# A change to a kernel

A Trainium2 kernel in raw Bass. Each change is traced through the code before it is run; then its result is given, and at the end why.

## The inputs

From the reference program:

~~~python
D_MODEL = 1024
BATCH = 1
SEQ = 2048
DEPTH = 1
D_MIX = D_MODEL
D_RET = D_MIX // 2
D_POOL = D_MIX - D_RET
RET_HEADS = 8
RET_HEAD_DIM = D_RET // RET_HEADS
RET_CHUNK = 128
ROPE_BASE = 10000.0
POOL_WINDOWS = (2, 4, 8, 16)
POOL_GROUPS = len(POOL_WINDOWS)
POOL_GROUP_DIM = D_POOL // POOL_GROUPS
D_IN_PROJ = 4 * D_RET + D_POOL
N_EXPERTS = 32
TOP_K = 4
D_EXPERT = D_MODEL
SWIGLU_LIMIT = 7.0
SWIGLU_ALPHA = 1.702
PLE_DIM = 256
NORM_EPS = 1e-5
GN_EPS = 1e-5
D_MIX_2 = D_MODEL
ATTN_WIDTH = D_MIX_2 // 2
SSM_WIDTH = D_MIX_2 - ATTN_WIDTH
QK_NOPE_DIM = 128
QK_ROPE_DIM = 64
V_HEAD_DIM = 128
N_ATTN_HEADS = ATTN_WIDTH // V_HEAD_DIM
Q_RANK = D_MODEL // 4
KV_RANK = D_MODEL // 8
ROPE_THETA = 10000.0
Q_BLOCK = 128
SSM_GROUP_CH = 16
SSM_GROUPS = SSM_WIDTH // SSM_GROUP_CH
SSM_STATE = 64
DT_MIN = 1e-3
DT_MAX = 1e-1
EPS = 1e-6
SPLITS = (Q_RANK, KV_RANK, QK_ROPE_DIM, ATTN_WIDTH, SSM_WIDTH, SSM_WIDTH)
D_IN = sum(SPLITS)
_drawn_inputs = setup_inputs
def setup_inputs(seed=0):
    out = dict(first_inputs(seed))
    for name, value in second_inputs(seed + 1).items():
        if name != "x":
            out[name + "_2"] = value
    return out
def setup_inputs(seed=0):
    import zlib
    import numpy as np
    out = dict(_drawn_inputs(seed))
    spreads = {}
    factors = {'expert_b_gate_up': 4.244,
     'expert_b_down': 3.424,
     'norm_ple_w': 37.163,
     's5_lam_re_2': 200.0,
     'b_glu_2': 8.0,
     's5_lam_im_2': 30.176,
     's5_log_dt_2': 31.552,
     's5_b_re_2': 41.736,
     's5_b_im_2': 42.016,
     's5_c_re_2': 41.368,
     's5_c_im_2': 41.968}
    for name, (base, spread) in spreads.items():
        noise = np.random.default_rng([zlib.crc32(name.encode()), seed]).standard_normal(out[name].shape)
        drawn = base * np.exp(spread * noise) if base else spread * noise
        out[name] = __import__('jax').numpy.asarray(drawn.astype(out[name].dtype))
    for name, factor in factors.items():
        out[name] = (out[name] * factor).astype(out[name].dtype)
    return out
~~~

## The kernel

This version passes the check below. Parts that the changes do not touch are left out, as marked.

~~~python
from contextlib import ExitStack
import math
import numpy as np
import concourse.bass as bass
from concourse import mybir
F32 = mybir.dt.float32
I32 = mybir.dt.int32
U32 = mybir.dt.uint32
ALU = mybir.AluOpType
ACT = mybir.ActivationFunctionType
AX = mybir.AxisListType.X
P = 128
SEQ, D = 2048, 1024
TILES = SEQ // P
KD = D // P
BANK = 512
# ... lines 17 to 20 left out
PROJ = 4 * D_RET + 512
LOG_GAMMA = [math.log1p(-(2.0 ** (-5 - h))) for h in range(HEADS)]
NORM_EPS, GN_EPS = 1e-5, 1e-5
ROPE_HALF = 32
# ... lines 25 to 30 left out
E, TOPK, CAP = 32, 4, SEQ
# ... lines 32 to 37 left out
        self.eng, self.sem, self.base, self.n = eng, sem, 0, 0
    def start(self, base):
        self.base, self.n = base, 0
    def link(self, ins):
        self.n += 1
        ins.then_inc(self.sem, 1)
        self.eng.wait_ge(self.sem, self.base + self.n)
# ... lines 45 to 67 left out
def rsqrt(dve, ch, y, x, t, done=None):
# ... lines 69 to 89 left out
OUT_FIRST, OUT_LAST = 8, 16
# ... lines 91 to 94 left out
def mixer_phase(nc, I, S):
    with ExitStack() as ctx:
        sb = lambda name, shape, dt=F32: ctx.enter_context(nc.sbuf_tensor(name, shape, dt))
# ... lines 98 to 100 left out
        stage = sb("mixer_stage", [P, 5 * 1024])
        slots = [stage[:, n * 1024:(n + 1) * 1024] for n in range(SLOTS_IN)]
        HW = PROJ // 2
        raw_in = [stage[:, n * HW:(n + 1) * HW] for n in range(4)]
# ... lines 105 to 122 left out
        before = sb("before", [P, P])
# ... lines 124 to 135 left out
        sin = sb("sin", [P, TILES, ROPE_HALF])
        cos = sb("cos", [P, TILES, ROPE_HALF])
# ... lines 138 to 151 left out
        turns = rope_a
# ... lines 153 to 157 left out
        ang = sT[:, 4:8, :].rearrange("p a (t f) -> p (a t) f", f=ROPE_HALF)
# ... lines 159 to 184 left out
        TR = pb("TR", 2 * BANK)
# ... lines 186 to 199 left out
        ctx.enter_context(nc.allow_non_contiguous_dma(reason="small vectors, a word per partition"))
# ... lines 201 to 342 left out
            def body(t):
                pool.wait_ge(s["pos_done"], t + 1)
                pool.sem_inc(s["slots_seen"], 1)
                for k in range(TOPK):
                    pool.indirect_dma_start(
                        S["tok_list"], bass.IndirectOffsetOnAxis(ap=pos_cur[:, k:k + 1], axis=0),
                        tok_cur[:, :], None).then_inc(s["scattered"], 16)
# ... lines 350 to 650 left out
        def _(pe):
# ... lines 652 to 684 left out
            def project_out(part, n, half, c, skipped):
                out, first, j = TR[:, n * BANK:(n + 1) * BANK], 4 * (1 - part), OUT_FIRST + 4 * part + 2 * n
# ... lines 687 to 821 left out
STAGES = 5
# ... lines 823 to 826 left out
KP = 2
# ... lines 828 to 830 left out
def split_product(pe, out, high, low, short, w_high, w_low, ks, first, last):
    for k in ks:
        pe.matmul(out, high(k), w_high(k), start=(k == first), stop=False)
# ... lines 834 to 837 left out
def gate_rows(w_lo):
    return w_lo[:, 0:GU_CHUNKS, :, :].rearrange("p c k n -> p (c k n)").bitcast(F32).rearrange("p (k n) -> p k n", n=D)
def expert_phase(nc, I, S):
    with ExitStack() as ctx:
        sb = lambda name, shape, dt=F32: ctx.enter_context(nc.sbuf_tensor(name, shape, dt))
        pb = lambda name, w: ctx.enter_context(nc.psum_tensor(name, [P, w], F32))
# ... lines 844 to 850 stand in the diff
        ids = sb("ids", [P, 1], I32)
        rows = sb("rows", [P, D])
        x_hl = sb("x_hl", [P, KD, 2, P], F32R)
        x_hi, x_lo = (x_hl[:, :, n, :] for n in range(2))
        x_bf = sb("x_bf", [P, KD, P], BF16)
# ... lines 856 to 860 left out
        gate, up = (pre[:, :].rearrange("p (j two) -> p j two", two=2)[:, :, n] for n in range(2))
# ... lines 862 to 871 left out
        st_in = [sem(f"st_in{b}") for b in range(STAGES)]
        bg_in = [s[f"bg_in{c}"] for c in range(GU_CHUNKS)]
        ctx.enter_context(nc.allow_non_contiguous_dma(reason="a tile's token numbers, a word per partition"))
        s.update({f"st_in{b}": x for b, x in enumerate(st_in)})
        ctx.callback(clear_semaphores, nc, dict(s))
        s.update({n: S["keep"].enter_context(nc.semaphore(n)) for n in ("ids_in", "rows_in")})
# ... lines 878 to 881 left out
        def experts(eng, first, mid, last):
# ... lines 883 to 893 left out
            eng.sem_inc(s["tables_seen"], 1)
# ... lines 895 to 908 left out
        def _(sp):
            def load(m, e):
                c, ks, staged = place(m)
                name, col = ("expert_w_gate_up", c) if c < GU_CHUNKS else ("expert_w_down", c - GU_CHUNKS)
                w = I[name][0, bass.ds(e, 1), ks.start * P:ks.stop * P, col * BANK:(col + 1) * BANK].squeeze(0)
                sp.dma_start(staged, w.rearrange("(k p) n -> p k n", p=P)).then_inc(st_in[m % STAGES], 16)
            e = read(sp, "order", 0, E - 1)
            for m in range(N_UNITS):
                if m >= STAGES:
                    sp.wait_ge(s["lo_done"], m - STAGES + 1)
                load(m, e)
            with sp.Fori(1, E) as i:
                e = read(sp, "order", i, E - 1)
                for m in range(N_UNITS):
                    sp.wait_ge(s["lo_done"], i * N_UNITS + (m - STAGES + 1))
                    load(m, e)
            for k in range(KD):
# ... lines 926 to 931 stand in the diff
            make_identity(pool, ch, ident[:, :], s["ident_ready"])
            pool.wait_ge(S["scattered"], 16 * TOPK * TILES)
            pool.sem_inc(s["ids_seen"], 1)
            def gather(slot, g, n):
# ... lines 936 to 939 left out
                pool.sem_inc(s["rows_free"], 1)
                pool.wait_ge(s["ids_in"], g * 32 + 32)
                pool.sem_inc(s["ids_seen"], 1)
# ... lines 943 to 945 left out
                pool.sem_inc(s["ids_free"], 1)
# ... lines 947 to 950 left out
            def first(i, g):
# ... lines 952 to 959 left out
        def _(act):
# ... lines 961 to 969 left out
            def high(e, m):
                c, ks, staged = place(m)
                act.wait_ge(st_in[m % STAGES], (e * (N_UNITS // STAGES) + (m // STAGES + 1)) * 16)
                act.activation(w_hi[:, c, ks, :], staged, ACT.Copy).then_inc(s["hi_done"], 1)
            def tanh_of(g, c, n=P):
# ... lines 975 to 977 left out
                act.activation(act_of(c)[0:n], gate[0:n], ACT.Tanh, scale=ALPHA / 2).then_inc(s["tanh_ready"], 1)
# ... lines 979 to 994 left out
            def first(i, g):
# ... lines 996 to 1064 left out
            act.sem_inc(s["y_stored"], 16)
# ... lines 1066 to 1076 left out
            act.sem_inc(s["y_seen"], 1)
        @block.vector
        def _(dve):
            ch = Chain(dve, s["dve_chain"])
            dve.sem_inc(s["gu_taken"], 1)
            dve.sem_inc(s["y_taken"], 1)
            def low(e, m):
                c, ks, staged = place(m)
                dve.wait_ge(s["hi_done"], e * N_UNITS + (m + 1))
                dve.tensor_tensor(w_lo[:, c, ks, :], staged, w_hi[:, c, ks, :], ALU.subtract).then_inc(s["lo_done"], 1)
            def x_low(g):
                dve.wait_ge(s["x_hi_ready"], g + 1)
                dve.tensor_tensor(x_lo[:, :, :], TX[:, :].rearrange("p (k c) -> p k c", c=P), x_hi[:, :, :],
                                  ALU.subtract).then_inc(s["x_ready"], 1)
            def a_low(g, n, rows=P):
                ks = A_PARTS[n]
                dve.wait_ge(s["a_hi_ready"], g * 3 + (n + 1))
                dve.scalar_tensor_tensor(a_hl[:, ks, 1, 0:rows], turned(ks)[:, :, 0:rows], 0.5, a_hl[:, ks, 0, P - rows:P],
                                         ALU.mult, ALU.subtract).then_inc(s["a_ready"], 1)
            def gates(e, g, c, n=P):
# ... lines 1097 to 1108 left out
                dve.tensor_scalar(gate[0:n], gate[0:n], LIMIT, None, ALU.min).then_inc(s["gate_ready"], 1)
# ... lines 1110 to 1118 left out
                    dve.sem_inc(s["dve_chain"], EXPERT_LINKS - ch.n)
# ... lines 1120 to 1126 left out
            def first(i, g):
# ... lines 1128 to 1173 left out
            def tables():
# ... lines 1175 to 1194 left out
                dve.sem_inc(s["tables_ready"], 1)
# ... lines 1196 to 1199 left out
            shape = [P, TILES * TOPK, E]
# ... lines 1201 to 1219 left out
            def last(e, g, n):
                if n is None:
                    for c, work in enumerate((row_starts, experts_of_rows, rows_of_pairs)):
                        gates(e, g, c)
                        dve.sem_inc(s["low_free"], 1)
# ... lines 1225 to 1229 left out
                    dve.sem_inc(s["low_free"], 1)
# ... lines 1231 to 1271 left out
        def _(pe):
# ... lines 1273 to 1349 left out
            pe.sem_inc(s["xT_ps"], 1)
            pe.wait_ge(s["ident_ready"], 1)
            transpose_rows(0)
            experts(pe, lambda i, g: tile(i, g, new=True), lambda i, t, g: tile(i, g, HALF), lambda i, g, after: tile(i, g))
EXPERT_LINKS = 4 * GU_CHUNKS + 1
PLE = 256
Q_RANK, KV_RANK, ROPE_D, ATTN_W, SSM_W = 256, 128, 64, 512, 512
Z_COLS = Q_RANK + KV_RANK + ROPE_D + ATTN_W + 2 * SSM_W
Z_KV, Z_KR, Z_GA = Q_RANK, Q_RANK + KV_RANK, Q_RANK + KV_RANK + ROPE_D
# ... lines 1359 to 1364 stand in the diff
    ch.link(dve.tensor_scalar(total, total, 1.0 / count, eps, ALU.mult, ALU.add))
    rsqrt(dve, ch, y, total, t, done)
INV_RMS_LINKS = 12
def combine_phase(nc, I, S):
    with ExitStack() as ctx:
        sb = lambda name, shape, dt=F32: ctx.enter_context(nc.sbuf_tensor(name, shape, dt))
        pb = lambda name, w: ctx.enter_context(nc.psum_tensor(name, [P, w], F32))
        sem = lambda name: ctx.enter_context(nc.semaphore(name))
        w_gate = gate_rows(S["w_lo_gate"])
        w_ple = sb("w_ple", [P, PLE // P, D])
        w_hi = sb("w_in2_hi", [P, KD, Z_COLS], F32R)
        w_lo = sb("w_in2_lo", [P, KD, Z_COLS], BF16)
        gain_ple = sb("gain_ple", [P, KD])
        gain_pre = sb("gain_pre", [P, KD])
        gain_final = sb("gain_final", [P, D])
        ident = sb("ident3", [P, P])
        slots = [sb(f"slots{u}", [P, TOPK], I32) for u in range(2)]
        y_rows = S["w_lo_gate"][:, GU_CHUNKS:, :, :].rearrange("p c k n -> p (c k n)").bitcast(F32).rearrange("p (k n) -> p k n", n=D)
        h = sb("h", [P, 2, D])
        p_sb = sb("p_sb", [P, 2, PLE])
        hT = sb("hT", [P, KD, P])
        pT = sb("pT", [P, PLE // P, P])
# ... lines 1387 to 1427 stand in the diff
        @block.sync
        def _(sp):
            def load(t, par):
                sp.dma_start(h[:, par, :], h_t[bass.ds(t, 1)].squeeze(0)).then_inc(s["h_loaded"], 16)
                sp.dma_start(p_sb[:, par, :], p_t[bass.ds(t, 1)].squeeze(0)).then_inc(s["h_loaded"], 16)
            def store(t, par, has_next):
                sp.wait_ge(s["x2_done"], t + 1)
                sp.dma_start(x2_t[bass.ds(t, 1)].squeeze(0), h[:, par, :]).then_inc(s["x2_stored"], 16)
                if has_next:
                    sp.wait_ge(s["sumsq_2"], t + 1)
                    sp.wait_ge(s["x2T_ps"], t + 1)
                    sp.wait_ge(s["x2_stored"], t * 16 + 16)
                    load(t + 2, par)
                sp.wait_ge(s["z_sb"], (t + 1) * len(Z_CHUNKS))
                sp.wait_ge(s["z_normed"], t + 1)
                if not is_step(t, 0):
                    sp.wait_ge(s["z_stored"], t * 16)
                sp.dma_start(z_t[bass.ds(t, 1)].squeeze(0), z_sb[:, par, :]).then_inc(s["z_stored"], 16)
            load(0, 0)
            sp.dma_start(gain_ple[:, :], I["norm_ple_w"][0].rearrange("(k p) -> p k", p=P)).then_inc(s["gain_ple_in"], 16)
            sp.dma_start(gain_pre[:, :], I["pre_norm_g_2"][0].rearrange("(k p) -> p k", p=P)).then_inc(s["gains"], 16)
            sp.dma_start(gain_final[:, :], I["final_norm_w"].partition_broadcast(P)).then_inc(s["gains"], 16)
            for k in range(PLE // P):
# ... lines 1451 to 1461 stand in the diff
            for r, name in enumerate(("s5_b_re_2", "s5_b_im_2")):
                for d in range(2):
                    src = I[name][0, d].rearrange("(q g) p h -> q (g p) h", g=2).rearrange("q r h -> r q h")
                    sp.dma_start(b_raw[:, r, d * QS:(d + 1) * QS, :], src).then_inc(s["b_in"], 16)
            for t in (0, 1):
                store(t, t, True)
            with sp.Fori(1, TILES // 2 - 1) as i:
# ... lines 1469 to 1472 left out
            sp.wait_ge(s["x2_stored"], 16 * TILES)
            sp.wait_ge(s["z_stored"], 16 * TILES)
        @block.gpsimd
        def _(pool):
            ch = Chain(pool, s["pool_chain"])
            make_identity(pool, ch, ident[:, :], s["ident_ready"])
            def gather(t, par, has_prev):
                if has_prev:
                    pool.wait_ge(s["y_used"], t)
                    pool.sem_inc(s["y_seen"], 1)
                ch.link(pool.tensor_copy(slots[par][:, :], S["pos"][:, bass.ds(t * TOPK, TOPK)]))
                pool.sem_inc(s["y_seen"], 1)
# ... lines 1485 to 1488 left out
                pool.sem_inc(s["y_seen"], 1)
            gather(0, 0, False)
            gather(1, 1, True)
            base = ch.n
            with pool.Fori(1, TILES // 2) as i:
# ... lines 1494 to 1510 stand in the diff
                act.wait_ge(s["h2_done"], t + 1)
                act.activation(squares[:, :], h[:, par, :], ACT.Square, accum_out=ss_h[:, :]).then_inc(s["sumsq_h"], 1)
            def copy_hT(t):
                act.wait_ge(s["hT_ps"], t + 1)
                act.activation(hT[:, 0:4, :], TR[:, 0:BANK], ACT.Copy)
                act.activation(hT[:, 4:8, :], TR[:, BANK:], ACT.Copy).then_inc(s["hT_sb"], 1)
            def copy_pT(t):
                act.wait_ge(s["pT_ps"], t + 1)
                act.activation(pT[:, :, :], PP[:, 0:PLE], ACT.Copy).then_inc(s["pT_sb"], 1)
# ... lines 1520 to 1526 left out
            def gate(t):
                act.wait_ge(s["g_ps"], t + 1)
                act.wait_ge(s["rstd_h_ready"], t + 1)
                act.activation(tanh[:, 0:BANK], G[:, 0:BANK], ACT.Tanh, scale=rstd_h[:, :])
                act.activation(tanh[:, BANK:], G[:, BANK:], ACT.Tanh, scale=rstd_h[:, :]).then_inc(s["tanh_done"], 1)
# ... lines 1532 to 1537 left out
            def copy_z(t, par, n, has_prev):
                lo, hi = Z_CHUNKS[n]
                act.wait_ge(s["z_ps"], t * len(Z_CHUNKS) + (n + 1))
                if n == 0:
                    act.wait_ge(s["rstd_2_ready"], t + 1)
                    if has_prev:
                        act.wait_ge(s["z_stored"], t * 16 - 16)
                act.activation(z_sb[:, par, lo:hi], Z[n % 2][:, 0:hi - lo], ACT.Copy,
                               scale=rstd_2[:, par:par + 1]).then_inc(s["z_sb"], 1)
            def square_z(t, par):
                act.wait_ge(s["z_sb"], t * len(Z_CHUNKS) + 1)
                if not is_step(t, 0):
                    act.wait_ge(s["z_normed"], t)
                act.activation(squares[:, 0:Z_KV], z_sb[:, par, 0:Z_KV], ACT.Square, accum_out=ss_z[:, 0:1])
                act.activation(squares[:, Z_KV:Z_KR], z_sb[:, par, Z_KV:Z_KR], ACT.Square, accum_out=ss_z[:, 1:2]).then_inc(s["sumsq_z"], 1)
            def high_weights(halves):
                for n in halves:
                    act.wait_ge(s[f"proj_in{n % 4}"], 16 * (n // 4 + 1))
                    act.activation(half_of(w_hi, n), raw_in[n % 4], ACT.Copy,
                                   scale=gain_pre[:, n // 2:n // 2 + 1]).then_inc(s["proj_hi"], 1)
            def body(t, par, has_this, has_next, has_prev):
                if not is_step(t, 0):
                    copy_x2T(t - 1)
                if has_this:
                    gate(t)
                    square_3(t, par)
                if not is_step(t, 0):
                    copy_z(t - 1, 1 - par, 0, has_prev)
                if has_this:
                    square_2(t, par)
                if not is_step(t, 0):
                    act.wait_ge(s["sumsq_2"], t + (1 if has_this else 0))
                    square_z(t - 1, 1 - par)
                    copy_z(t - 1, 1 - par, 1, has_prev)
                    if has_next:
                        act.wait_ge(s["sumsq_z"], t)
                        square_h(t + 1, 1 - par)
                    copy_z(t - 1, 1 - par, 2, has_prev)
# ... lines 1576 to 1598 stand in the diff
            high_weights((11, 12))
            square_2(0, 0)
            copy_pT(1)
            high_weights(range(13, 16))
            body(1, 1, True, True, False)
            body(2, 0, True, True, False)
            with act.Fori(1, TILES // 2 - 2) as i:
# ... lines 1606 to 1612 left out
        def _(dve):
            ch = Chain(dve, s["dve_chain"])
            def low_x2(t):
                dve.wait_ge(s["x2T_ps"], t + 1)
                for n in range(2):
                    dve.wait_ge(s["x2_hi_ready"], t * 2 + (n + 1))
                    dve.tensor_tensor(x2_lo[:, 4 * n:4 * n + 4, :], TR[:, n * BANK:(n + 1) * BANK].rearrange("p (k c) -> p k c", k=4),
                                      x2_hi[:, 4 * n:4 * n + 4, :], ALU.subtract).then_inc(s["x2T_sb"], 1)
            def add_rows(t, par):
                dve.wait_ge(s["y_in"], t * (16 * TOPK) + 16 * TOPK)
                dve.wait_ge(s["h_loaded"], t * 32 + 32)
# ... lines 1624 to 1629 left out
                dve.sem_inc(s["y_used"], 1)
                dve.sem_inc(s["h2_done"], 1)
# ... lines 1632 to 1635 left out
            def finish(t, par, has_prev, meanwhile=((), ())):
# ... lines 1637 to 1648 left out
                if has_prev:
                    dve.wait_ge(s["z_sb"], (t - 1) * len(Z_CHUNKS))
# ... lines 1651 to 1654 left out
            def norm_z(t, par):
                dve.wait_ge(s["sumsq_z"], t + 1)
# ... lines 1657 to 1659 left out
                dve.tensor_scalar(z_sb[:, par, 0:Z_KV], z_sb[:, par, 0:Z_KV], rstd_z[:, 0:1], None, ALU.mult)
                dve.tensor_scalar(z_sb[:, par, Z_KV:Z_KR], z_sb[:, par, Z_KV:Z_KR], rstd_z[:, 1:2], None,
                                  ALU.mult).then_inc(s["z_normed"], 1)
            def low_weights(halves):
                for n in halves:
                    dve.wait_ge(s["proj_hi"], n + 1)
                    dve.scalar_tensor_tensor(half_of(w_lo, n), raw_in[n % 4], gain_pre[:, n // 2:n // 2 + 1], half_of(w_hi, n),
                                             ALU.mult, ALU.subtract).then_inc(s["proj_lo"], 1)
            dve.wait_ge(s["gain_ple_in"], 16)
# ... lines 1669 to 1677 stand in the diff
            low_weights((8, 9))
            finish(0, 0, False, ((10,), (11,)))
            scale_of(1)
            low_weights(range(12, 16))
            base = ch.n
            low_x2(0)
            finish(1, 1, False)
# ... lines 1685 to 1690 stand in the diff
                    low_x2(i * 2 + (u - 1))
                    finish(i * 2 + u, u, True)
                    combine(i * 2 + (u + 1), 1 - u)
                    norm_z(i * 2 + (u - 1), 1 - u)
                assert ch.n == per, ch.n
            tt = lambda out, a, b, op: dve.tensor_tensor(out, a, b, op)
            def steps():
                im = par_[:, 1, :]
                dve.wait_ge(s["raw_sb"], 1)
                dve.tensor_scalar(lre, par_[:, 0, :], -1e-4, None, ALU.min)
                ch.link(dve.tensor_copy(dt, par_[:, 2, :]))
                exact_exp(dve, ch, dt, num, t5, den)
                tt(mag, lre, dt, ALU.mult)
                ch.link(tt(ang, im, dt, ALU.mult))
                reduce_angles(dve, ch, ang, turns)
                dve.sem_inc(s["ang_ready"], 1)
                exact_exp(dve, ch, mag, num, t5, den)
                tt(den, lre, lre, ALU.mult)
                ch.link(tt(t5, im, im, ALU.mult))
                ch.link(tt(den, den, t5, ALU.add))
                ch.link(dve.reciprocal(den, den))
            def powers():
                im = par_[:, 1, :]
                dve.wait_ge(s["sines"], 1)
# ... lines 1715 to 1728 left out
                for n in (1, 2, 4):
                    shape = [P, n, 2, DQ]
                    a = pw[:, 1:1 + n, :, :]
                    by = [pw[:, n, r, :].unsqueeze(1).unsqueeze(1).to_broadcast(shape) for r in range(2)]
                    tt(pw_t[0][:, 0:n, :, :], a, by[0], ALU.mult)
                    ch.link(tt(pw_t[1][:, 0:n, :, :], a[:, :, ::-1, :], by[1], ALU.mult))
                    out = pw[:, 1 + n:1 + 2 * n, :, :]
                    tt(out[:, :, 0, :], pw_t[0][:, 0:n, 0, :], pw_t[1][:, 0:n, 0, :], ALU.subtract)
                    ch.link(tt(out[:, :, 1, :], pw_t[0][:, 0:n, 1, :], pw_t[1][:, 0:n, 1, :], ALU.add))
                for r in range(2):
                    dve.tensor_copy(lr2[:, r, :], pw[:, T, 0, :])
                dve.tensor_copy(li2[:, 0, :], pw[:, T, 1, :])
                dve.tensor_scalar(li2[:, 1, :], pw[:, T, 1, :], -1.0, None, ALU.mult)
            def inputs_map():
                dve.wait_ge(s["b_in"], 64)
                f = [fac[:, r, :].unsqueeze(2).to_broadcast([P, DQ, GC]) for r in range(2)]
                for r, op in ((0, ALU.subtract), (1, ALU.add)):
# ... lines 1746 to 1780 stand in the diff
            def turn(t, par):
                pe.wait_ge(s["h2_done"], t + 1)
                for k in range(KD):
                    mm = pe.transpose(TR[:, k * P:(k + 1) * P], h[:, par, k * P:(k + 1) * P], ident[:, :])
                mm.then_inc(s["hT_ps"], 1)
            def turn_p(t, par):
                if not is_step(t, 0):
                    pe.wait_ge(s["h3_done"], t)
                for k in range(PLE // P):
                    mm = pe.transpose(PP[:, k * P:(k + 1) * P], p_sb[:, par, k * P:(k + 1) * P], ident[:, :])
                mm.then_inc(s["pT_ps"], 1)
            def turn_raw():
                pe.wait_ge(s["raw_ready"], 1)
                for n in range(3):
                    mm = pe.transpose(PP[:, BANK + n * DQ:BANK + (n + 1) * DQ], raw[:, n, :], ident[0:DQ, 0:DQ])
                mm.then_inc(s["raw_ps"], 1)
            def gate(t):
                pe.wait_ge(s["hT_sb"], t + 1)
                if not is_step(t, 0):
                    pe.wait_ge(s["tanh_done"], t)
                for n in range(2):
                    if is_step(t, 1) and n == 1:
                        turn_p(1, 1)
                    for k in range(KD):
                        if is_step(t, 0) and n == 0:
                            pe.wait_ge(s["gate_scaled"], k + 1)
                        mm = pe.matmul(G[:, n * BANK:(n + 1) * BANK], hT[:, k, :], w_gate[:, k, n * BANK:(n + 1) * BANK],
                                       start=(k == 0), stop=(k == KD - 1))
                mm.then_inc(s["g_ps"], 1)
            def small_product(t):
# ... lines 1811 to 1817 stand in the diff
                        mm = pe.matmul(PP[:, n * BANK:(n + 1) * BANK], pT[:, k, :], w_ple[:, k, n * BANK:(n + 1) * BANK],
                                       start=(k == 0), stop=(k == PLE // P - 1))
                mm.then_inc(s["pp_ps"], 1)
            def body(t, par, has_prev, has_this, has_next):
                if has_this and not is_step(t, 1):
                    gate(t)
                pe.wait_ge(s["x2_done"], t)
                for k in range(KD):
                    mm = pe.transpose(TR[:, k * P:(k + 1) * P], h[:, 1 - par, k * P:(k + 1) * P], ident[:, :])
                mm.then_inc(s["x2T_ps"], 1)
                if has_this:
                    small_product(t)
                pe.wait_ge(s["x2T_sb"], t * 3)
                if is_step(t, 1):
                    pe.wait_ge(s["proj_lo"], 2 * KD)
                for n, (lo, hi) in enumerate(Z_CHUNKS):
# ... lines 1834 to 1856 stand in the diff
A_HEADS, NOPE, VD = 4, 128, 128
QH = NOPE + ROPE_D
A_SCALE = QH ** -0.5
Z_ATTN = Z_GA
QUADS = TILES // 4
RANK = KV_RANK
GS, GC, NS = 32, 16, 64
QS = GS // 2
DQ = 2 * QS
T = 8
CHUNKS = SEQ // T
CT = CHUNKS // P
SLOTS = T + 1
# ... lines 1870 to 1893 left out
def state_tables(S):
# ... lines 1895 to 1898 left out
    lr2, li2, pw, b_bar = views
# ... lines 1900 to 1910 left out
def states_phase(nc, I, S):
    with ExitStack() as ctx:
        sb = lambda name, shape, dt=F32: ctx.enter_context(nc.sbuf_tensor(name, shape, dt))
        sem = lambda name: ctx.enter_context(nc.semaphore(name))
        X, pw, b_bar, A1 = (S[n] for n in ("X", "pw", "b_bar", "A1"))
# ... lines 1916 to 1932 left out
        cos, sin = S["cos"], S["sin"]
# ... lines 1934 to 1937 left out
        turns = per_state[:, 0:TILES * ROPE_HALF].rearrange("p (t f) -> p t f", f=ROPE_HALF)
# ... lines 1939 to 1947 left out
        ctx.enter_context(nc.allow_non_contiguous_dma(reason="small parameter tables"))
# ... lines 1949 to 1958 left out
        def out_tables(dve, ch, d, part):
            qs = slice(d * QS + part * part_g, d * QS + (part + 1) * part_g)
            shape = [P, part_g, SLOTS, GC]
# ... lines 1962 to 1973 left out
        def _(sp):
# ... lines 1975 to 1985 left out
            sp.dma_start(S["g_aside"][:, 0:QS], G[:, 0:QS, :, :]).then_inc(s["g_put"], 16)
            sp.wait_ge(s["G_ready"], 2)
            sp.dma_start(S["g_aside"][:, QS:], G[:, QS:, :, :]).then_inc(s["g_put"], 16)
            sp.wait_ge(s["s_act"], DQ)
# ... lines 1990 to 2008 left out
        def _(act):
# ... lines 2010 to 2016 left out
            act.activation(cos[:, :, :], cos[:, :, :], ACT.Sin, scale=0.5).then_inc(s["sines"], 1)
# ... lines 2018 to 2040 left out
            for n in range(16):
                act.wait_ge(s["w_ps"], n + 1)
                d, first = n // 8, n % 8 // 2 * 8 + n % 2
# ... lines 2044 to 2050 left out
        def _(dve):
            ch = Chain(dve, s["dve_chain"])
            tt = lambda out, a, b, op: dve.tensor_tensor(out, a, b, op)
            for n in range(16):
                if n == 4:
# ... lines 2056 to 2058 left out
                    shape = [P, TILES, ROPE_HALF]
# ... lines 2060 to 2145 left out
def attention_phase(nc, I, S):
    with ExitStack() as ctx:
        sb = lambda name, shape, dt=F32: ctx.enter_context(nc.sbuf_tensor(name, shape, dt))
# ... lines 2149 to 2171 left out
        cos, sin = S["cos"], S["sin"]
# ... lines 2173 to 2202 left out
        ctx.enter_context(nc.allow_non_contiguous_dma(reason="gains, a word per partition"))
# ... lines 2204 to 2325 left out
            def body(t, par, has_prev, has_next):
                for h in range(A_HEADS):
                    u = t * A_HEADS + h
                    if h == 0 and has_prev:
                        latent_out(t - 1)
                    for j in range(2):
                        act.wait_ge(s["pt_ps"], u * 4 + (j + 1))
                        act.activation(probsT[:, j, :], PT[j][:, :], ACT.Copy).then_inc(s["pt_act"], 1)
                    if h == 2 and has_next:
                        copy_qr(t + 1, 1 - par)
                    if h < A_HEADS - 1:
                        exps(u + 1, par, h + 1)
                    elif has_next:
                        exps(u + 1, 1 - par, 0)
                    if h == 0 and has_next:
                        copy_qn(t + 1, 1 - par)
# ... lines 2342 to 2349 left out
        def _(dve):
# ... lines 2351 to 2373 left out
            def rope_q(t):
                dve.wait_ge(s["qr_ps"], t + 1)
                q = Q[:, 0:A_HEADS * ROPE_D].rearrange("p (h two f) -> p h two f", h=A_HEADS, two=2)
                shape = [P, A_HEADS, ROPE_HALF]
# ... lines 2378 to 2399 left out
            def body(t, par, has_prev, has_next, reused):
                for h in range(A_HEADS):
                    u = t * A_HEADS + h
                    if h < A_HEADS - 1 or has_next:
                        maxima(u + 1, (h + 1) % A_HEADS)
                    if h == 0 and has_prev:
                        normed(t - 1, 1 - par, reused)
                    if h == 2 and has_next:
                        low_qr(t + 1, 1 - par)
                    for j in (2, 3):
                        dve.wait_ge(s["pt_ps"], u * 4 + (j + 1))
                        dve.tensor_copy(probsT[:, j, :], PT[j % 2][:, :]).then_inc(s["pt_dve"], 1)
                    if h == 0 and has_next:
                        low_qn(t + 1, 1 - par)
                    if h == 1 and has_next:
                        rope_q(t + 1)
# ... lines 2416 to 2546 left out
def outputs_phase(nc, I, S):
    with ExitStack() as ctx:
        sb = lambda name, shape, dt=F32: ctx.enter_context(nc.sbuf_tensor(name, shape, dt))
        sem = lambda name: ctx.enter_context(nc.semaphore(name))
        X = S["X"]
# ... lines 2552 to 2562 left out
        ctx.enter_context(nc.allow_non_contiguous_dma(reason="a part of the groups' tables"))
# ... lines 2564 to 2572 left out
        def _(sp):
            for k, (a, b) in enumerate(OUT_PARTS):
                for d in range(2):
                    qs = slice(d * QS + a, d * QS + b)
# ... lines 2577 to 2650 left out
def output_phase(nc, I, S):
    with ExitStack() as ctx:
        sb = lambda name, shape, dt=F32: ctx.enter_context(nc.sbuf_tensor(name, shape, dt))
# ... lines 2654 to 2696 left out
        ctx.enter_context(nc.allow_non_contiguous_dma(reason="gains, a word per partition"))
# ... lines 2698 to 2720 left out
            def body(t, par):
                sp.wait_ge(s["gelu_ready"], t + 1)
                load_y(t + 2, par)
                if t > 2:
                    store(t - 3, 1 - par)
                    sp.wait_ge(s["x_loaded"], t * 16 - 16)
                    load_x(t - 1, 1 - par)
                sp.wait_ge(s["silu_ready"], t + 1)
                load_g(t + 2, par)
                sp.wait_ge(s["cat_ready"], t + 1)
                load_a(t + 2, par)
# ... lines 2732 to 2764 left out
        def _(act):
# ... lines 2766 to 2781 left out
            def high_weights():
                act.wait_ge(s["out_in"], 16 * KD)
                act.wait_ge(s["gains"], 64)
                for k in range(KD):
                    act.activation(outw(w_hi)[:, k, :], outw(w_in)[:, k, :], ACT.Copy,
                                   scale=gain_out[:, k:k + 1]).then_inc(s["w_high"], 1)
# ... lines 2788 to 2834 left out
        def _(dve):
# ... lines 2836 to 2850 left out
            def low_gelu(t):
                dve.wait_ge(s["g_hi_ready"], t + 1)
                dve.scalar_tensor_tensor(g_lo[:, :, :], TG[:, :].rearrange("p (k c) -> p k c", k=KS), 0.5, g_hi[:, :, :],
                                         ALU.mult, ALU.subtract).then_inc(s["gT_sb"], 1)
            def low_cat(t):
                for n, part in enumerate(HALVINGS):
                    dve.wait_ge(s["c_hi_ready"], t * 2 + (n + 1))
                    dve.scalar_tensor_tensor(c_lo[:, 4 * n:4 * n + 4, :], TC[:, n * BANK:(n + 1) * BANK].rearrange("p (k c) -> p k c", k=4),
                                             part, c_hi[:, 4 * n:4 * n + 4, :], ALU.mult, ALU.subtract).then_inc(s["cT_sb"], 1)
# ... lines 2860 to 2891 left out
            def low_weights():
                for k in range(KD):
                    dve.wait_ge(s["w_high"], k + 2)
                    dve.scalar_tensor_tensor(outw(w_lo)[:, k, :], outw(w_in)[:, k, :], gain_out[:, k:k + 1], outw(w_hi)[:, k, :],
                                             ALU.mult, ALU.subtract).then_inc(s["w_low"], 1)
            def body(t, par, has_prev, has_two, has_three, has_next, reused):
                low_gelu(t)
                if has_prev:
                    low_cat(t - 1)
                if has_three:
                    add_x(t - 3, 1 - par, reused)
                bias(t)
                if has_next:
                    gelu_in(t + 1, 1 - par)
                unit(t)
                if has_next:
                    gelu_out(t + 1, 1 - par)
                gates(t, par)
                join(t, par, has_prev, has_two)
                if is_step(t, 0):
                    low_weights()
            gelu_in(0, 0)
            gelu_out(0, 0)
            dve.wait_ge(s["gains"], 64)
            dve.wait_ge(s["w_high"], 1)
            dve.tensor_tensor(glu(w_lo), glu(w_in), glu(w_hi), ALU.subtract).then_inc(s["w_low"], 1)
# ... lines 2918 to 2920 left out
            base = ch.n
# ... lines 2922 to 2936 left out
        def _(pe):
            pe.wait_ge(s["ident_ready"], 1)
# ... lines 2939 to 2977 left out
def two_blocks(nc, I, out):
    with ExitStack() as ctx:
        sb = lambda name, shape, dt: ctx.enter_context(nc.sbuf_tensor(name, shape, dt))
        dram = lambda name, shape, dt=F32: nc.dram_tensor(name, shape, dt, kind="Internal").ap()
        S = {
# ... lines 2983 to 2992 left out
            "scattered": ctx.enter_context(nc.semaphore("scattered")),
# ... lines 2994 to 2996 left out
            "y": dram("expert_rows", [Y_ROWS, D]),
            "w_in_lo": dram("w_in_lo", [2 * PROJ // BANK, P, 4 * BANK], BF16),
            "w_out_rows": dram("w_out_rows", [4, P, 2 * BANK]),
            "x2": dram("x2", [SEQ, D]),
            "z": dram("z", [SEQ, Z_COLS]),
# ... lines 3002 to 3004 left out
            "g_aside": dram("g_aside", [P, DQ, 2, SLOTS * GC]),
            "lags": dram("lags", [GC, GS, LAGS]),
            "toep": dram("toep", [P, GS, P]),
            "out": out[0],
        }
        mixer_phase(nc, I, S)
# ... lines 3011 to 3021 stand in the diff
                held = lambda name, shape: latents.enter_context(nc.sbuf_tensor(name, shape, F32))
                S.update({"probs": held("probs", [P, 2, SEQ]), "cos": held("cos4", [P, TILES, ROPE_HALF]),
                          "sin": held("sin4", [P, TILES, ROPE_HALF])})
                states_phase(nc, I, S)
# ... lines 3026 to 3043 left out
~~~

## The check

Each version is built for the chip and then run in the instruction-level simulator with its race detector on. The run must end, and the outputs must be finite and agree with the reference within bounds. A version can fail by a data race, a semaphore race, a deadlock, NaN or inf, wrong values, a read of memory that it has not written, or a refusal by the build. The simulator fills memory that was never written with NaN and refuses most reads of bytes that still belong to an earlier tile.

## Change 1, to the kernel above

~~~diff
--- before.py
+++ after.py
@@ -844,7 +844,7 @@
         sem = lambda name: ctx.enter_context(nc.semaphore(name))
         w_hi = sb("w_hi", [P, CHUNKS_W, KD, BANK], F32R)
         w_lo = S["w_lo_gate"]
-        stage = sb("stage", [P, STAGES, KP, BANK])
+        stage = S["stage"]
         b_gu = sb("b_gu", [P, 2 * FF])
         b_d = sb("b_d", [P, D])
         ident = sb("ident2", [P, P])
@@ -926,6 +926,8 @@
                 if k % 2 == 0:
                     sp.wait_ge(s["low_free"], k // 2 + 1)
                 sp.dma_start(gate_rows(S["w_lo_gate"])[:, k, :], I["ple_gate_w"][0, k * P:(k + 1) * P, :]).then_inc(S[f"gate_in{k}"], 16)
+            for n in range(4):
+                sp.dma_start(raw_half(S["stage"], n), half_of_map(I, n)).then_inc(S[f"proj_in{n}"], 16)
         @block.gpsimd
         def _(pool):
             ch = Chain(pool, s["pool_chain"])
@@ -1359,6 +1361,13 @@
 Z_U, Z_GS = Z_GA + ATTN_W, Z_GA + ATTN_W + SSM_W
 Z_CHUNKS = [(c, min(c + BANK, Z_COLS)) for c in range(0, Z_COLS, BANK)]
 EPS = 1e-6
+HALF_Z = Z_COLS // 2
+def on_stage(stage, first, count):
+    return stage[:, :, :, :].rearrange("p b k n -> p (b k n)")[:, first:first + count]
+def raw_half(stage, n):
+    return on_stage(stage, n % 4 * HALF_Z, HALF_Z)
+def half_of_map(I, n):
+    return I["w_in_2"][0, n // 2 * P:(n // 2 + 1) * P, n % 2 * HALF_Z:n % 2 * HALF_Z + HALF_Z]
 def is_step(t, n):
     return isinstance(t, int) and t == n
 def inv_rms(dve, ch, y, total, t, count, eps, done=None):
@@ -1387,41 +1396,40 @@
         x2_hi = sb("x2_hi", [P, KD, P], F32R)
         x2_lo = sb("x2_lo", [P, KD, P], F32R)
         x2_bf = sb("x2_bf", [P, KD, P], BF16)
-        tanh = sb("tanh3", [P, D])
-        z_sb = sb("z_sb", [P, 2, Z_COLS])
+        z_sb = on_stage(S["stage"], 0, 2 * Z_COLS).rearrange("p (u c) -> p u c", u=2)
+        tanh = on_stage(S["stage"], 2 * Z_COLS, D)
+        par_ = on_stage(S["stage"], 2 * Z_COLS + D, 3 * DQ).rearrange("p (n q) -> p n q", n=3)
         squares = sb("squares3", [P, D], mybir.dt.bfloat16)
         ss_h, ss_3, ss_2, rstd_h, rstd_3, nt = (sb(n, [P, 1]) for n in ("ss_h", "ss_3", "ss_2", "rstd_h", "rstd_3", "nt"))
         rstd_2 = sb("rstd_2", [P, 2])
         ss_z, rstd_z, nt_z = (sb(n, [P, 2]) for n in ("ss_z", "rstd_z", "nt_z"))
-        raw = sb("raw5", [DQ, 3, P])
+        scratch = sb("raw5", [P, 3 * P])
+        raw = scratch[0:DQ, :].rearrange("q (n p) -> q n p", n=3)
         logdt = sb("logdt5", [DQ, 2])
         b_raw = sb("b_raw5", [P, 2, DQ, GC])
         lr2, li2, pw, b_bar, A1 = (S[n] for n in ("lr2", "li2", "pw", "b_bar", "A1"))
         work = S["beside"][:, TABLE_WORDS:]
         cut = lambda at, n: work[:, at * DQ:(at + n) * DQ].rearrange("p (n q) -> p n q", n=n)
-        par_, fac = cut(10, 3), cut(13, 2)
-        lre, dt, mag, ang, turns, sin, cos, den, num, t5 = [cut(n, 1)[:, 0, :] for n in range(10)]
+        fac = cut(13, 2)
+        lre, dt, mag, ang, turns, sin, cos, den, num, t5 = [scratch[:, n * DQ:(n + 1) * DQ] for n in range(10)]
         pw_t = [cut(15 + 8 * n, 8).rearrange("p (n r) q -> p n r q", r=2) for n in range(2)]
         b_t = [cut(31 + GC * n, GC).rearrange("p h q -> p (h q)").rearrange("p (q h) -> p q h", q=DQ) for n in range(2)]
         EIGHT = QS // 2
-        FOUR = QS // 4
-        tmp_p = [b_raw[:, n, :, :].rearrange("p (s q) h -> p q s h", q=FOUR) for n in range(2)]
         tmp_a = [work[:, n * EIGHT * P:(n + 1) * EIGHT * P].rearrange("p (q s h) -> p q s h", q=EIGHT, s=T) for n in range(2)]
         TR = pb("TR3", 2 * BANK)
         G = pb("G3", 2 * BANK)
         PP = pb("PP3", 2 * BANK)
         Z = [pb("Z0", BANK), pb("Z1", BANK)]
-        HW = Z_COLS // 2
-        raw_in = [z_sb[:, n // 2, n % 2 * HW:n % 2 * HW + HW] for n in range(4)]
-        half_of = lambda w, n: w[:, n // 2, n % 2 * HW:n % 2 * HW + HW]
-        names = [f"proj_in{n}" for n in range(4)] + """gain_ple_in gains ple_in ident_ready gate_scaled proj_hi proj_lo y_seen y_used h_loaded h2_done hT_ps hT_sb pT_ps
+        raw_in = [raw_half(S["stage"], n) for n in range(4)]
+        half_of = lambda w, n: w[:, n // 2, n % 2 * HALF_Z:n % 2 * HALF_Z + HALF_Z]
+        names = """gain_ple_in gains ple_in ident_ready gate_scaled proj_hi proj_lo y_seen y_used h_loaded h2_done hT_ps hT_sb pT_ps
             pT_sb sumsq_h rstd_h_ready g_ps tanh_done pp_ps h3_done sumsq_3 x2_done sumsq_2 rstd_2_ready x2T_ps x2_hi_ready x2T_sb
-            z_ps z_sb x2_stored z_stored dve_chain pool_chain params b_in raw_ready raw_ps raw_sb ang_ready sines sumsq_z z_normed
-            map_ready""".split()
+            z_ps z_sb x2_stored z_stored dve_chain pool_chain params b_in raw_ready raw_ps raw_sb ang_ready sines sumsq_z z_normed""".split()
         s = {n: sem("c_" + n) for n in names}
         ctx.enter_context(nc.allow_non_contiguous_dma(reason="gains, a word per partition"))
         ctx.callback(clear_semaphores, nc, dict(s))
         s.update({n: S["keep"].enter_context(nc.semaphore(n)) for n in ('y_in',)})
+        s.update({f"proj_in{n}": S[f"proj_in{n}"] for n in range(4)})
         block = ctx.enter_context(nc.Block())
         tiles = lambda ap: ap.rearrange("(t p) d -> t p d", p=P)
         h_t, x2_t, z_t, p_t = tiles(S["h1"]), tiles(S["x2"]), tiles(S["z"]), tiles(I["p"][0, 0])
@@ -1451,11 +1459,9 @@
                 sp.dma_start(w_ple[:, k, :], I["ple_proj_w"][0, k * P:(k + 1) * P, :]).then_inc(s["ple_in"], 16)
             sp.wait_ge(s["h_loaded"], 32)
             load(1, 1)
-            for n in range(2 * KD):
-                if n > 3:
-                    sp.wait_ge(s["proj_lo"], n - 3)
-                k, cols = n // 2, slice(n % 2 * HW, n % 2 * HW + HW)
-                sp.dma_start(raw_in[n % 4], I["w_in_2"][0, k * P:(k + 1) * P, cols]).then_inc(s[f"proj_in{n % 4}"], 16)
+            for n in range(4, 2 * KD):
+                sp.wait_ge(s["proj_lo"], n - 3)
+                sp.dma_start(raw_in[n % 4], half_of_map(I, n)).then_inc(s[f"proj_in{n % 4}"], 16)
             for n, name in enumerate(("s5_lam_re_2", "s5_lam_im_2")):
                 sp.dma_start(raw[:, n, :], I[name][0].rearrange("d (q g) p -> (d q) (g p)", g=2)).then_inc(s["params"], 16)
             sp.dma_start(logdt[:, :], I["s5_log_dt_2"][0].rearrange("d (q g) -> (d q) g", g=2)).then_inc(s["params"], 16)
@@ -1494,17 +1500,6 @@
                 ch.start(i * 2 + (base - 2))
                 for u in range(2):
                     gather(i * 2 + u, u, True)
-            ch.start(TILES + base - 2)
-            pool.wait_ge(s["map_ready"], 1)
-            shape = [P, FOUR, T, GC]
-            for q in range(DQ - EIGHT, DQ, FOUR):
-                qs = slice(q, q + FOUR)
-                p = [pw[:, 0:T, i, qs].rearrange("p s q -> p q s").unsqueeze(3).to_broadcast(shape) for i in range(2)]
-                b = [b_bar[:, i, qs, :].unsqueeze(2).to_broadcast(shape) for i in range(2)]
-                for r, op in ((0, ALU.subtract), (1, ALU.add)):
-                    pool.tensor_tensor(tmp_p[0], b[r], p[0], ALU.mult)
-                    ch.link(pool.tensor_tensor(tmp_p[1], b[1 - r], p[1], ALU.mult))
-                    ch.link(pool.tensor_tensor(A1[:, qs, r, :].rearrange("p q (s h) -> p q s h", h=GC), tmp_p[0], tmp_p[1], op))
         @block.scalar
         def _(act):
             def square_h(t, par):
@@ -1576,23 +1571,22 @@
                     if has_next:
                         copy_hT(t + 1)
                         copy_pT(t + 1)
-                        if is_step(t, TILES - 2):
+                        if is_step(t, TILES - 3):
                             act.wait_ge(s["raw_ps"], 1)
                             act.activation(par_[:, :, :], PP[:, BANK:BANK + 3 * DQ], ACT.Copy).then_inc(s["raw_sb"], 1)
                     copy_z(t - 1, 1 - par, 3, has_prev)
-                    if is_step(t, TILES - 2):
+                    if is_step(t, TILES - 3):
                         act.wait_ge(s["ang_ready"], 1)
                         act.activation(sin, ang, ACT.Sin)
                         act.activation(cos, ang, ACT.Sin, scale=0.5).then_inc(s["sines"], 1)
             act.wait_ge(s["gains"], 32)
-            high_weights((0, 1))
+            high_weights(range(4))
+            copy_pT(0)
             copy_hT(0)
-            high_weights((2, 3))
             square_h(0, 0)
-            copy_pT(0)
             high_weights(range(4, 9))
+            gate(0)
             square_h(1, 1)
-            gate(0)
             copy_hT(1)
             high_weights((9, 10))
             square_3(0, 0)
@@ -1669,9 +1663,10 @@
             for k in range(KD):
                 dve.wait_ge(S[f"gate_in{k}"], 16)
                 dve.tensor_scalar(w_gate[:, k, :], w_gate[:, k, :], gain_ple[:, k:k + 1], None, ALU.mult).then_inc(s["gate_scaled"], 1)
+            dve.wait_ge(s["gains"], 32)
+            low_weights(range(4))
             add_rows(0, 0)
-            dve.wait_ge(s["gains"], 32)
-            low_weights(range(5))
+            low_weights((4,))
             scale_of(0)
             low_weights((5, 6, 7))
             add_rows(1, 1)
@@ -1685,6 +1680,9 @@
             combine(2, 0)
             norm_z(0, 0)
             per = (ch.n - base) * 2
+            dve.wait_ge(s["params"], 48)
+            dve.tensor_copy(raw[:, 2, :].rearrange("q (g p) -> q g p", g=2),
+                            logdt[:, :].unsqueeze(2).to_broadcast([DQ, 2, NS])).then_inc(s["raw_ready"], 1)
             with dve.Fori(1, TILES // 2 - 1) as i:
                 ch.start(i * per + (base - per // 2))
                 for u in range(2):
@@ -1746,35 +1744,34 @@
                     tt(b_t[0][:, :, :], f[0], b_raw[:, r, :, :], ALU.mult)
                     ch.link(tt(b_t[1][:, :, :], f[1], b_raw[:, 1 - r, :, :], ALU.mult))
                     ch.link(tt(b_bar[:, r, :, :], b_t[0][:, :, :], b_t[1][:, :, :], op))
-                dve.sem_inc(s["map_ready"], 1)
             def into_states(eighths):
-                shape = [P, EIGHT, T, GC]
                 for n in eighths:
-                    d, r, qs = n // 4, n % 2, slice(n // 2 * EIGHT, (n // 2 + 1) * EIGHT)
+                    d, r = n // 4, n % 2
+                    qs, shape = slice(n // 2 * EIGHT, (n // 2 + 1) * EIGHT), [P, EIGHT, T, GC]
                     by = pw[:, 0:T, :, qs] if d else pw[:, T - 1::-1, :, qs]
                     p = [by[:, :, i, :].rearrange("p s q -> p q s").unsqueeze(3).to_broadcast(shape) for i in range(2)]
                     b = [b_bar[:, i, qs, :].unsqueeze(2).to_broadcast(shape) for i in range(2)]
                     tt(tmp_a[0], b[r], p[0], ALU.mult)
                     ch.link(tt(tmp_a[1], b[1 - r], p[1], ALU.mult))
                     ch.link(tt(A1[:, qs, r, :].rearrange("p q (s h) -> p q s h", h=GC), tmp_a[0], tmp_a[1], ALU.add if r else ALU.subtract))
-            dve.wait_ge(s["params"], 48)
-            dve.tensor_copy(raw[:, 2, :].rearrange("q (g p) -> q g p", g=2),
-                            logdt[:, :].unsqueeze(2).to_broadcast([DQ, 2, NS])).then_inc(s["raw_ready"], 1)
             ch.start(base + per // 2 + per * (TILES // 2 - 2))
+            steps()
             low_x2(TILES - 3)
             finish(TILES - 2, 0, True)
             combine(TILES - 1, 1)
             norm_z(TILES - 3, 1)
-            steps()
+            powers()
+            inputs_map()
+            dve.wait_ge(s["g_ps"], TILES)
+            into_states(range(0, 1))
             low_x2(TILES - 2)
             finish(TILES - 1, 1, True)
-            powers()
-            inputs_map()
+            into_states(range(1, 3))
             norm_z(TILES - 2, 0)
             low_x2(TILES - 1)
-            into_states(range(0, 3))
+            into_states(range(3, 6))
             norm_z(TILES - 1, 1)
-            into_states(range(3, 6))
+            into_states(range(6, 8))
         @block.tensor
         def _(pe):
             pe.wait_ge(s["ident_ready"], 1)
@@ -1811,7 +1808,7 @@
                 pe.wait_ge(s["pT_sb"], t + 1)
                 if is_step(t, 0):
                     pe.wait_ge(s["ple_in"], 16 * (PLE // P))
-                if is_step(t, TILES - 1):
+                if is_step(t, TILES - 2):
                     pe.wait_ge(s["raw_sb"], 1)
                 for n in range(2):
                     for k in range(PLE // P):
@@ -1834,23 +1831,25 @@
                     if n == len(Z_CHUNKS) - 1 and has_next:
                         turn(t + 1, 1 - par)
                         turn_p(t + 1, 1 - par)
-                        if is_step(t, TILES - 2):
+                        if is_step(t, TILES - 3):
                             turn_raw()
                     if has_prev or n > 1:
                         pe.wait_ge(s["z_sb"], (t - 1) * len(Z_CHUNKS) + (n - 1))
                     split_product(pe, Z[n % 2][:, 0:hi - lo], lambda k: x2_hi[:, k, :], lambda k: x2_lo[:, k, :],
                                   lambda k: x2_bf[:, k, :], lambda k: w_hi[:, k, lo:hi], lambda k: w_lo[:, k, lo:hi],
                                   range(KD), 0, KD - 1).then_inc(s["z_ps"], 1)
+            turn_p(0, 0)
+            small_product(0)
             turn(0, 0)
-            turn_p(0, 0)
             gate(0)
             turn(1, 1)
-            small_product(0)
             gate(1)
             body(1, 1, False, True, True)
-            with pe.Fori(1, TILES // 2 - 1) as i:
+            with pe.Fori(1, TILES // 2 - 2) as i:
                 body(i * 2, 0, True, True, True)
                 body(i * 2 + 1, 1, True, True, True)
+            body(TILES - 4, 0, True, True, True)
+            body(TILES - 3, 1, True, True, True)
             body(TILES - 2, 0, True, True, True)
             body(TILES - 1, 1, True, True, False)
             body(TILES, 0, True, False, False)
@@ -3011,11 +3010,14 @@
         with ExitStack() as joined:
             S["w_lo_gate"] = joined.enter_context(nc.sbuf_tensor("w_lo_gate", [P, CHUNKS_W, KD, BANK], BF16))
             S.update({f"gate_in{k}": ctx.enter_context(nc.semaphore(f"gate_in{k}")) for k in range(KD)})
+            S.update({f"proj_in{n}": ctx.enter_context(nc.semaphore(f"proj_in{n}")) for n in range(4)})
             words = S["w_lo_gate"][:, :, :, :].rearrange("p c k n -> p (c k n)").bitcast(F32)
             S["shared"], S["beside"] = words[:, 0:DQ * 2 * P], words[:, DQ * 2 * P:]
             S.update(state_tables(S))
-            expert_phase(nc, I, S)
-            combine_phase(nc, I, S)
+            with ExitStack() as staged:
+                S["stage"] = staged.enter_context(nc.sbuf_tensor("stage", [P, STAGES, KP, BANK], F32))
+                expert_phase(nc, I, S)
+                combine_phase(nc, I, S)
             S.update({n: ctx.enter_context(nc.semaphore(n)) for n in ("w_q_in", "w_kv_in", "gains_in", "z_keys_in", "z_queries_in", "lags_stored")})
             S["X"] = joined.enter_context(nc.sbuf_tensor("X", [P, CHUNKS + 1, 2, DQ], F32))
             with ExitStack() as latents:
~~~

### Trace

1. Hunks in order.
 - Expert `stage` becomes `S["stage"]`, 5\*2\*512 = 5120 words per partition.
 - Expert SP queue: four prefetches into `raw_half(S["stage"], n)`, incrementing `S["proj_in{n}"]`.
 - New helpers `on_stage`, `raw_half`, `half_of_map`.
 - Combine: `z_sb`, `tanh`, `par_` become views of stage; `raw` and the step temporaries become views of `scratch`; `tmp_p`, `map_ready` go; `proj_in` comes from S.
 - Combine SP: projection loads start at n = 4.
 - Pool: the A1 block is removed.
 - ACT: raw copy and sines move from t = 14 to t = 13; prologue has `copy_pT(0)` ahead of `copy_hT(0)` and `gate(0)` ahead of `square_h(1, 1)`.
 - DVE: `low_weights(range(4))` ahead of `add_rows(0, 0)`; raw copy before the loop; `steps()` before `low_x2(13)`; a `g_ps` wait; `into_states` covers 8 eighths.
 - PE: `turn_raw` at 13; `raw_sb` wait at 14; prologue starts with `turn_p(0, 0)` and `small_product(0)`; loop ends at t = 11.
 - `two_blocks`: semaphores and the `staged` stack.

2. Do the stage views fit? Z_COLS = 256+128+64+512+1024 = 1984. `z_sb` takes words 0..3967, `tanh` 3968..4991, `par_` 4992..5087, and 5088 is below 5120. HALF_Z = 992, so the four raw halves cover 0..3967, exactly `z_sb`. The first `z_sb` write, `copy_z(0, ...)`, waits `z_ps`; PE's product waits `pe.wait_ge(s["proj_lo"], 2 * KD)`. The raw halves are read by then, so the views fit.

3. Space in combine, bytes per partition: w_ple 8192, w_hi 63488, w_lo 31744, gains 4160, ident 512, slots 32, h 8192, p_sb 2048, hT 4096, pT 1024, x2 parts 10240, squares 2048, small 56, scratch 1536, logdt 8, b_raw 4096, w_lo_gate 49152, stage 20480. The sum is 211104. The Trainium skill's SBUF page gives about 208 KiB usable, 212992. The net growth is 20480 - 4096 - 15872 = 512. What S holds besides is mostly in omitted lines; `pos` is about 256. No overflow is shown.

4. Can the prefetch overwrite a stage buffer still being read? SP has just passed `low_free` >= 4 (k = 6). DVE increments that after `gates` of the last tile, and the printed `low` reads for the last expert belong to weight preparation before that tile. The bodies of `first` and `experts` are omitted, so full proof is not on the page. Nothing printed contradicts the order. Combine's `proj_in` waits 16\*(n//4+1) agree: 16 from the prefetch, then one load at a time per semaphore behind `proj_lo` n-3.

5. Pool block removed together with `map_ready`, both ends. The replacement eighths n = 6, 7 give qs = 24..31, d = 1, forward `pw[:, 0:T]`, subtract for r = 0 and add for r = 1, the same arithmetic. `tmp_a` needs 2\*8\*128 = 2048 words of `work`, the same as before.

6. A1 lies in `shared`, words 0..8191, which is also `w_gate`. Could `into_states(0)` overwrite weights PE still reads? `dve.wait_ge(s["g_ps"], TILES)` requires 16, one per `gate`, so `gate(15)` has finished. It can be met: `gate(15)` needs `copy_hT(15)`, which follows `combine(15, 1)`, issued on DVE before the wait.

7. Late steps. PE's loop i = 1..5 gives t = 2..11, then 12, 13, 14, 15, 16 as Python ints, so `is_step(13)` holds. `turn_raw` writes PP's second bank after `turn_p(14)`, which waits `h3_done` >= 14. ACT copies it at t = 13, and `small_product(14)` waits `raw_sb`. DVE's loop ends with `combine(14)` and `norm_z(12)`, enough for ACT to reach the raw copy. `steps()` then gives `ang_ready` before ACT needs it. No cycle appears; ACT's tail calls are omitted, but its loop bound leaves 13 as an int if it covers 3..12.

8. `scratch`: `lre` overwrites `raw` on partitions 0..31. DVE first waits `raw_sb`, which follows `raw_ps`, so the transposes have ended. The temporaries take 320 of 384 words. `powers()` writes into the y_rows area only after `combine(15, 1)` has consumed the last gather. Chain base: the raw copy is unlinked, so the count on `dve_chain` still matches the base given to `ch.start`; `per` is computed above the copy and stays the same.

9. ACT prologue: `copy_pT(0)` waits `pT_ps` >= 1, now the first PE work, so no hang there. `high_weights(range(4))` has its data from the prefetch. DVE's `low_weights(range(4))` needs only `gains` and `proj_hi`.

10. PE prologue. Old order: `turn(0, 0)`, then `turn_p(0, 0)`. New order: `turn_p(0, 0)`, `small_product(0)`, `turn(0, 0)`. What does `turn_p(0, 0)` wait for?
 - Its only wait is under `if not is_step(t, 0)`, skipped at t = 0.
 - Its read is `p_sb[:, par, k * P:(k + 1) * P]`, par 0.
 - The bytes are written by SP's `load(0, 0)`: `sp.dma_start(p_sb[:, par, :], ...).then_inc(s["h_loaded"], 16)`.
 - The old cover was `turn`'s `pe.wait_ge(s["h2_done"], t + 1)`. DVE raises `h2_done` in `add_rows(0, 0)`, after `dve.wait_ge(s["h_loaded"], t * 32 + 32)`; 32 counts both h and p.
 - In the new order that wait comes after `small_product(0)`.

11. Does another wait close it? PE's earlier wait is `pe.wait_ge(s["ident_ready"], 1)`, raised by Pool's `make_identity`, which is not tied to `h_loaded`. The hunk context shows nothing else between that wait and the definitions. SP's own `sp.wait_ge(s["h_loaded"], 32)` signals nobody on PE. The load is issued in this phase, so the phase boundary does not order it either. Nothing orders the PE transpose after the DMA write of `p_sb[:, 0, :]`. The DMA page gives a fixed cost of about 2 µs and names the completion semaphore as the only sign of landing; PE never sees it.

12. Remaining places: `turn_p(1, 1)` runs inside `gate(1)`, after `turn(1, 1)` has waited `h2_done` >= 2, hence `h_loaded` >= 64. `small_product(0)` has its own `ple_in` wait, and `gate(0)` its `gate_scaled` waits. Only tile 0 is exposed.

13. Weighing: the unordered pair, SP's DMA write of `p_sb[:, 0, :]` against PE's transpose read, exists on every schedule, at the start of combine. If the read comes early it would also take bytes that `load(0, 0)` has not yet written, so wrong values are the alternative. With the race detector on, a data race is the forecast. The unproved prefetch order and the narrow space rank well below it.

Verdict before the run: it fails with a data race (chance of passing: 4 in 100).

### Result

The version failed with a data race.

~~~text
RaceCondition: Single-core race (core 0)
READ(p_sb) without proper synchronization with prior op WRITE(p_sb) that updates c_h_loaded to 32, but this READ only waited on c_h_loaded >= 0. The prior op is SDMA packets on HWDGE queue of SP (qSPDynamicHW) engines 0,1,2,3,4,5,6,7,8,9,10,11,12,13,14,15 (#1244 on engine 0).
Prior Instruction I-13928 :  SP DMACopy out=[dt.float32@p_sb_set:[[512, 128], [1, 256]]] in=[dt.float32@in_p_dram_set:[[256, 128], [1, 256]]] queue=qSPDynamicHW mode=Copy oob_is_err=True cce_op=AluOpType.bypass single_packet=False ant_dge_precooked=True  update:S[c_h_loaded]+=16
Current Instruction I-15901 :  PE Matmult wait:S[c_ident_ready]>=1 out=[dt.float32@PP3_set:[[1024, 128], [1, 128]]] in=[dt.float32@ident3_set:[[128, 128], [1, 128]], dt.float32@p_sb_set:[[512, 128], [1, 128]]] start_tensor_calc=True stop_tensor_calc=True is_transpose=True tile_size=(128, 128) tile_position=(0, 0) 
~~~

## Trying a fix

Steps 10 and 11 found it: `WRITE(p_sb)` is the second DMA of `load(0, 0)`, taking `c_h_loaded` to 32, and the Matmult is the first transpose of `turn_p(0, 0)`, waiting only for `c_ident_ready`. PE needs `h_loaded` at 32 before that call.

~~~diff
--- before.py
+++ after.py
@@ -1839,4 +1839,5 @@
                                   lambda k: x2_bf[:, k, :], lambda k: w_hi[:, k, lo:hi], lambda k: w_lo[:, k, lo:hi],
                                   range(KD), 0, KD - 1).then_inc(s["z_ps"], 1)
+            pe.wait_ge(s["h_loaded"], 32)
             turn_p(0, 0)
             small_product(0)
~~~

The count 32 needs both full increments of `load(0, 0)`, so h and p have landed. The next increments come from `load(1, 1)`, issued after SP itself waits for 32, so the uncounted ones are ordered and safe. SP's load waits for nothing on PE, so no cycle arises, and no space is added. Later `turn_p` calls follow `turn`'s `h2_done` wait. The main risk is a later fault hidden by this one, in the reused stage or the moved tail. Chance of passing: 86 in 100.

The patched version passed the check.

The run confirms that a wait on `h_loaded` closes the race and that no second fault lay behind it in the simulator; the patched version was not run on a chip. The patch cures the fault and keeps `small_product(0)` ahead of `turn(0, 0)`. It waits for more than the read needs: the count 32 also includes the load of `h`, which `turn_p(0, 0)` does not read. A separate semaphore for `p_sb` would avoid that.

## Why change 1 failed

The rule that decides the case is on the Trainium skill's DMA page: data has landed only once the full increment has arrived. Before the change `turn(0, 0)` stood first on PE, and its wait for `h2_done` carried DVE's `h_loaded` wait in `add_rows(0, 0)` over to the transposes of `p_sb`. A chip has no such order either, so harm is possible there (not run).

The trace in hindsight. The trace's forecast was right. Step 10 decided it and step 11 closed the other covers. Steps 4 and 7 lean on left-out lines: `first` and `experts`, and ACT's tail. Step 3 names what S holds besides as mostly omitted, so its total is not complete. The patched version settles the open doubts of steps 3 and 4 for build and simulator only: the space suffices, and the prefetch into stage draws no report. It also bears out step 7's reading that no cycle appears. None of these was a second fault.

To carry over. When a prologue is reordered on one engine, list for each moved read the wait that an earlier neighbour supplied, and check that some wait ahead of the moved read still orders it after the full count of the DMA that writes its bytes, either directly or through another engine's wait, above all where its own wait is skipped at the first step.
